# A change to a kernel

A Trainium2 kernel in raw Bass. Each change is traced through the code before it is run; then its result is given, and at the end why.

## The inputs

From the reference program:

~~~python
D_MODEL = 1024
BATCH = 1
SEQ = 1024
DEPTH = 1
MLA_HEADS = 8
MLA_NOPE = 64
MLA_ROPE = 32
MLA_V = 64
MLA_QK = MLA_NOPE + MLA_ROPE
MLA_Q_RANK = 256
MLA_KV_RANK = 128
RET_HEADS = 4
RET_DK = 64
RET_DV = 128
CHUNK = 128
Q_BLOCK = 128
D_FF = 4 * D_MODEL
ROPE_BASE = 10000.0
EPS = 1e-5
MLA_WIDTH = MLA_HEADS * MLA_V
RET_WIDTH = RET_HEADS * RET_DV
MIX_WIDTH = MLA_WIDTH + RET_WIDTH
ALPHA = (2.0 * DEPTH) ** 0.25
BETA = (8.0 * DEPTH) ** -0.25
IN_SPLITS = (MLA_Q_RANK, MLA_KV_RANK, MLA_ROPE,
             RET_HEADS * RET_DK, RET_HEADS * RET_DK, RET_WIDTH, RET_WIDTH)
IN_WIDTH = sum(IN_SPLITS)
IN_OFFSETS = tuple(int(v) for v in np.cumsum(IN_SPLITS)[:-1])
DEPTH_2 = 2
GRID_W = 64
CTX_LEN = 256
EPS_2 = 1e-6
A_WIDTH = D_MODEL // 2
A_CONV_W = 31
B_GROUPS = 4
B_WIDTH = D_MODEL // 2
B_GROUP_DIM = B_WIDTH // B_GROUPS
C_WIDTH = D_MODEL // 2
C_CONV_W = 3
HEAD_DIM = 64
N_Q_HEADS = (D_MODEL // 2) // HEAD_DIM
N_KV_HEADS = max(N_Q_HEADS // 4, 1)
WINDOW = 128
def setup_inputs(seed=0):
    out = dict(first_inputs(seed))
    for name, value in second_inputs(seed + 1).items():
        if name != "x":
            out[name + "_2"] = value
    return out
def setup_inputs(seed=0):
    import zlib
    import numpy as np
    out = dict(_drawn_inputs(seed))
    spreads = {}
    factors = {'ln_in_b': 2.671,
     'b_ada': 5.873,
     'mla_q_norm': 8.0,
     'w_uq': 7.744,
     'mla_kv_norm': 8.0,
     'ret_gn_g': 8.0,
     'ret_gn_b': 8.0,
     'ln1_b': 2.723,
     'ln2_b': 2.805,
     'ctx_2': 44.679,
     'c_ctx_2': 3.06,
     'e_norm_2': 8.0,
     'e_b_mod_2': 5.225,
     'e_a_conv_b_2': 8.0,
     'e_a_ln_g_2': 8.0,
     'e_a_ln_b_2': 8.0,
     'e_a_pw_b_2': 8.0,
     'o_norm_2': 7.707,
     'o_b_mod_2': 3.638,
     'o_sink_2': 8.0,
     'final_norm_2': 24.638}
    for name, (base, spread) in spreads.items():
        noise = np.random.default_rng([zlib.crc32(name.encode()), seed]).standard_normal(out[name].shape)
        drawn = base * np.exp(spread * noise) if base else spread * noise
        out[name] = __import__('jax').numpy.asarray(drawn.astype(out[name].dtype))
    for name, factor in factors.items():
        out[name] = (out[name] * factor).astype(out[name].dtype)
    return out
~~~

## The kernel

This version passes the check below. Parts that the changes do not touch are left out, as marked.

~~~python
from contextlib import ExitStack
import concourse.bass as bass
import numpy as np
from concourse import mybir
F32 = mybir.dt.float32
F32R = mybir.dt.float32r
BF16 = mybir.dt.bfloat16
I32 = mybir.dt.int32
ALU = mybir.AluOpType
ACT = mybir.ActivationFunctionType
AX = mybir.AxisListType
P = 128
D = 1024
KT = D // P
# ... lines 15 to 109 left out
def build_program(nc, A, out):
    ctx = ExitStack()
    with ctx:
# ... lines 113 to 117 left out
        def S(name):
            mine = named.setdefault(current[0], {})
            if name not in mine:
                mine[name] = banks_of_signals[current[0] % 2][len(mine)]
            return mine[name]
# ... lines 123 to 129 left out
        RAW = [at(f"RAW{s}", [P, KT, P], F32, 32 * kb + 4 * kb * s) for s in range(2)]
        WH = [at(f"WH{s}", [P, KT, P], F32R, 40 * kb + 4 * kb * s) for s in range(2)]
        WL = [at(f"WL{s}", [P, KT, P], F32R, 48 * kb + 4 * kb * s) for s in range(2)]
# ... lines 133 to 173 left out
        raw_used = [whole(f"raw_used{s}") for s in range(2)]
        w_split = [whole(f"w_split{s}") for s in range(2)]
# ... lines 176 to 178 left out
        w_high = whole("w_high")
# ... lines 180 to 192 left out
        def stage(name, progs, raw=None, units=0, dmas=(), per_unit=1):
            n_raw = sum(2 * n for n, _ in raw or [])
            stages.append(dict(name=name, progs=progs, raw=raw or [], r0=count["raw"], u0=count["unit"],
# ... lines 196 to 199 left out
        def info(name):
            return next(s for s in stages if s["name"] == name)
        def cols(w, c0):
            return lambda s, i: w[:, bass.ds(c0 + i * 256 + s * P, P)].rearrange("(k p) n -> p k n", p=P)
        def load_unit(sp, r2, s, src, view):
            need(sp, raw_used[s], r2)
            sp.dma_start(view, src).then_inc(raw_loaded[s], 16)
        def split_unit(pool, s, r2, u2):
            pool.wait_ge(raw_loaded[s], r2 * 16 + 16)
            need(pool, unit_done[s], u2)
            pool.sem_inc(split_begun, 1)
            pool.tensor_scalar(WH[s][:], RAW[s][:], 1.0, 0.0, ALU.mult, ALU.add).then_inc(w_high, 1)
            pool.wait_ge(w_high, u2 * 2 + s + 1)
            need(pool, w_split[s], u2)
            pool.tensor_tensor(WL[s][:], RAW[s][:], WH[s][:].bitcast(F32), ALU.subtract).then_inc(w_split[s], 1)
            pool.wait_ge(w_split[s], u2 + 1)
            pool.sem_inc(raw_used[s], 1)
        def split_one(pool, r, U, k):
            raw, hi, lo = RAW[r % 2][:, 0:k, :], WH[U % 2][:, 0:k, :], WL[U % 2][:, 0:k, :]
            pool.wait_ge(raw_loaded[r % 2], (r // 2) * 16 + 16)
            need(pool, unit_done[U % 2], U // 2)
            pool.tensor_scalar(hi, raw, 1.0, 0.0, ALU.mult, ALU.add).then_inc(w_high, 1)
            pool.wait_ge(w_high, U + 1)
            need(pool, w_split[U % 2], U // 2)
            pool.tensor_tensor(lo, raw, hi.bitcast(F32), ALU.subtract).then_inc(w_split[U % 2], 1)
            pool.wait_ge(w_split[U % 2], U // 2 + 1)
            pool.sem_inc(raw_used[r % 2], 1)
        def split_pairs(pool, r0, u0, n_pairs, per_unit):
            turns(pool, n_pairs, lambda i: [split_unit(pool, s, i * per_unit + r0 // 2, i + u0 // 2)
                                            for s in range(2)])
        def gemm_unit(pe, s, u2, T, acts, order=range(KT), ready=None, side=None):
# ... lines 231 to 233 left out
            pe.wait_ge(w_split[s], u2 + 1)
            need(pe, unit_freed[s], u2)
            for j, k in enumerate(order):
                if ready and k in ready:
                    pe.wait_ge(*ready[k])
                for part, i in ((WH, 0), (WH, 1), (WL, 0)):
                    first, last = j == 0 and part is WH and i == 0, j == KT - 1 and part is WL
# ... lines 241 to 245 left out
            if side and not ready:
                for k in range(KT):
                    for part, i in ((WH, 0), (WH, 1), (WL, 0)):
                        m = pe.matmul(M[s][:, 0:CTX], part[s][:, k, :], side[i][:, k, :],
                                      start=k == 0 and part is WH and i == 0, stop=k == KT - 1 and part is WL)
            m.then_inc(unit_done[s], 1)
        def lead_in(name, T, signal, tiles=range(KT), freed=None, side=None):
            def first_unit(pe):
# ... lines 254 to 256 left out
                gemm_unit(pe, 0, info(name)["u0"] // 2, T, (HH, HL),
                          [k for k in range(KT) if k not in ready] + list(tiles), ready, side)
            return first_unit
        def gemm_pairs(pe, u0, n_pairs, T, acts, led=False, side=None):
# ... lines 261 to 279 left out
        class Modulation:
# ... lines 281 to 293 left out
            def rows(self, dve, q):
# ... lines 295 to 309 left out
                dve.sem_inc(vec_used[g % 2], 1)
# ... lines 311 to 345 left out
        def start_sp(sp, r0):
# ... lines 347 to 352 left out
        def start_dve(dve):
            dve.memset(ONES[:], 1.0).then_inc(S("ones"), 1)
            dve.wait_ge(moved, info("start")["dma_end"])
# ... lines 356 to 370 left out
            for t in range(0, NT, 2):
                dve.tensor_scalar(XT[:, t, :], XT[:, t, :], MV[:, t, 0:1], RS[:, t:t + 1], ALU.subtract,
# ... lines 373 to 381 left out
            dve.sem_inc(ada_added, 1)
# ... lines 383 to 394 left out
            def low(f):
                dve.wait_ge(S("li_hi"), f + 1)
                dve.tensor_tensor(HL[:, f, :], T32L[f % 4][:], HH[:, f, :].bitcast(F32), ALU.subtract)\
                   .then_inc(S("li_lo"), 1)
            t32(0)
            for f in range(0, KT, 2):
                if f + 2 < KT:
                    t32(f + 2)
                low(f)
                low(f + 1)
            dve.wait_ge(S("li_lo"), KT)
            dve.sem_inc(ada_added, 1)
        def start_act(act):
            act.wait_ge(moved, info("start")["dma_end"])
# ... lines 409 to 501 left out
        def angles(dve, q, half):
# ... lines 503 to 505 left out
            def step(ins):
# ... lines 507 to 509 left out
            step(dve.tensor_copy(TURN[:], POSI[:, c]))
            step(dve.tensor_scalar(ang[:, c], TURN[:], vec(inv), None, ALU.mult))
            step(dve.tensor_scalar(TURN[:], ang[:, c], 1.0 / (2.0 * np.pi), MAGIC, ALU.mult, ALU.add))
            step(dve.tensor_scalar(TURN[:], TURN[:], -MAGIC, None, ALU.add))
            for part in TWO_PI_PARTS:
                step(dve.scalar_tensor_tensor(out=ang[:, c], in0=TURN[:], scalar=-part, in1=ang[:, c], op0=ALU.mult,
                                              op1=ALU.add))
            step(dve.tensor_scalar(ang[:, c], ang[:, c], PI_SAFE, -PI_SAFE, ALU.min, ALU.max))
# ... lines 518 to 536 left out
        def win_dve(dve):
            u0 = info("win")["u0"]
# ... lines 539 to 564 left out
        def win_act(act):
            u0 = info("win")["u0"]
# ... lines 567 to 588 left out
        def win_pe(pe):
            u0 = info("win")["u0"]
# ... lines 591 to 607 left out
        def win_sp(sp, r0):
            for j in range(4):
                load_unit(sp, (r0 + j) // 2, j % 2, win_unit(j), RAW[j % 2][:])
# ... lines 611 to 613 left out
            for j in range(16):
                if 2 <= j < 10:
                    sp.dma_start(SPILL[:, j - 2, :], X[:, j - 2, :]).then_inc(x_spilled, 16)
                if j >= 4:
                    load_unit(sp, (r0 + j) // 2, j % 2, win_unit(j), RAW[j % 2][:])
# ... lines 619 to 622 left out
        def win_pool(pool):
            r0, u0 = info("win")["r0"], info("win")["u0"]
            for j in range(16):
                if j < 2:
                    pool.wait_ge(ada_added, j + 1)
                split_one(pool, r0 + j, u0 + j, KT)
# ... lines 629 to 673 left out
        def rpre_dve(dve):
# ... lines 675 to 679 left out
            dve.wait_ge(moved, info("rpre")["dma_end"])
# ... lines 681 to 730 left out
        def ret_dve(dve):
# ... lines 732 to 767 left out
            for h in range(RET_HEADS):
                for c in range(NT):
                    o = VT[:, c, h * P:(h + 1) * P]
                    q = 4 * c + h
                    dve.tensor_scalar(o, o, MV[:, q, 0:1], RS[:, q:q + 1], ALU.subtract, ALU.mult)\
# ... lines 773 to 777 left out
            for h in range(RET_HEADS):
# ... lines 779 to 781 left out
                dve.tensor_tensor(HL[:, 4 + h, :], RG[:, h, :], HH[:, 4 + h, :].bitcast(F32),
                                  ALU.subtract).then_inc(S("ret_lo"), 1)
# ... lines 784 to 824 left out
        def ret_pool(pool):
            pool.wait_ge(moved, info("ret")["dma_end"])
# ... lines 827 to 846 left out
            for n, ((hi, lo), src) in enumerate(parts):
                pool.wait_ge(mla_split, n + 2)
                pool.tensor_tensor(lo, src, hi.bitcast(F32), ALU.subtract).then_inc(mla_split, 1)
# ... lines 850 to 853 left out
        causal, before = MASKS[:, P:2 * P], MASKS[:, 2 * P:3 * P]
# ... lines 855 to 902 left out
        def spread(pe, j):
            take(pe)
            if j == 0:
                pe.wait_ge(moved, info("mla")["dma_end"])
# ... lines 907 to 1034 left out
        def rope_rows(pe, h, high):
            j = h // 2
            if j == 0:
                pe.wait_ge(*((S("ml_rope_first"), 32) if high else (S("ml_rope_in0"), 32)))
# ... lines 1039 to 1042 left out
        def mla_act(act):
            def high(tiles, j, src, done):
# ... lines 1045 to 1047 left out
            def q_high(j):
                act.wait_ge(*((S("ml_qp"), j) if j else (mla_lead, 1)))
                high(QHT, j, M[1] if j else G[0], S("ml_qhi"))
            def k_high(j):
                act.wait_ge(*((S("ml_kp"), j) if j else (mla_lead, 2)))
                high(KHT, j, M[1] if j else G[1], S("ml_khi"))
            def v_high(j):
# ... lines 1055 to 1062 left out
                act.sem_inc(S("ml_free"), 1)
# ... lines 1064 to 1066 left out
            def put_row(h, c):
# ... lines 1068 to 1071 left out
                act.sem_inc(S("ml_free"), 1)
            def chunk(h, c):
# ... lines 1074 to 1097 left out
                act.sem_inc(S("ml_num"), 1)
# ... lines 1099 to 1140 left out
        def mla_dve(dve):
            def low(tiles, highs, j, src, ready, done):
                for odd in range(2):
                    b = (2 * j + odd) % 4
                    dve.wait_ge(ready, 2 * j + odd + 1)
                    dve.tensor_tensor(tiles[b][0:NOPE, :], src[64 * odd:64 * odd + 64, :],
                                      highs[b][0:NOPE, :].bitcast(F32), ALU.subtract).then_inc(done, 1)
                if j:
                    dve.wait_ge(done, 2 * j + 2)
                    dve.sem_inc(S("ml_free"), 1)
            def q_low(j):
                low(QLT, QHT, j, M[1] if j else G[0], S("ml_qhi"), S("ml_qlo"))
            def k_low(j):
                low(KLT, KHT, j, M[1] if j else G[1], S("ml_khi"), S("ml_klo"))
            def rope_plain(r):
# ... lines 1156 to 1159 left out
                if r:
                    dve.wait_ge(S("ml_rot"), 3 * r + 1)
                    dve.sem_inc(S("ml_free"), 1)
            def rope_swapped(r):
# ... lines 1164 to 1166 left out
                dve.sem_inc(S("ml_free"), 1)
                dve.tensor_tensor(QROT[:], QROT[:], QTMP[:], ALU.add).then_inc(S("ml_rot"), 1)
            def rope_low(r):
                dve.wait_ge(S("ml_qrh"), r + 1)
                dve.tensor_tensor(QR[r][1][:], QROT[:], QR[r][0][:].bitcast(F32), ALU.subtract).then_inc(S("ml_qr"), 1)
# ... lines 1172 to 1182 left out
            def normal(j):
# ... lines 1184 to 1186 left out
                dve.sem_inc(S("ml_free"), 1)
            def out_low(j):
                dve.wait_ge(S("ml_outh"), j + 1)
                dve.tensor_tensor(HL[:, j, :], NUM[j][:], HH[:, j, :].bitcast(F32), ALU.subtract).then_inc(S("ml_out"), 1)
# ... lines 1191 to 1227 left out
        def mla_pool(pool):
            r = slice(NOPE, MLA_QK)
            pool.wait_ge(mla_split, N_SPLIT)
            for b in range(4):
# ... lines 1232 to 1235 left out
                pool.tensor_tensor(KLT[b][r, :], KR[r, :], KHT[b][r, :].bitcast(F32), ALU.subtract).then_inc(S("ml_kr"), 1)
# ... lines 1237 to 1267 left out
        def out_part(pe, f, ks, ready=None):
            U, s = info("oout")["u0"] + f, f % 2
            if ks[0] == 0:
                pe.wait_ge(w_split[s], U // 2 + 1)
                need(pe, unit_freed[s], U // 2)
            for k in ks:
                if ready and k >= 4:
                    pe.wait_ge(S(ready), k - 3)
                for part, moving in ((WH, HH), (WH, HL), (WL, HH)):
                    for n in range(2):
                        m = pe.matmul(G[s][:, 512 * n:512 * n + 512], part[s][:, k, :],
                                      moving[:, k, 512 * n:512 * n + 512], start=(k == 0 and part is WH and moving is HH),
                                      stop=(k == KT - 1 and part is WL))
            if ks[-1] == KT - 1:
                m.then_inc(unit_done[s], 1)
        def turn_stage(tag, att, tile0, gate, tmp):
# ... lines 1284 to 1296 left out
            def dve_(dve):
# ... lines 1298 to 1303 left out
                def low(j):
                    dve.wait_ge(S(tag + "_hi"), j + 1)
                    dve.tensor_tensor(HL[:, tile0 + j, :], tmp[j % 2][:], HH[:, tile0 + j, :].bitcast(F32),
                                      ALU.subtract).then_inc(S(tag + "_lo"), 1)
                gated(0)
                gated(1)
                for j in range(2, 4):
                    low(j - 2)
                    gated(j)
                low(2)
                low(3)
# ... lines 1315 to 1323 left out
        def out_stage(name, w, X_, gate, led):
# ... lines 1325 to 1333 left out
            def dve_(dve):
                u0 = info(name)["u0"]
# ... lines 1336 to 1348 left out
            def act_(act):
                u0 = info(name)["u0"]
# ... lines 1351 to 1356 left out
            def pe_(pe):
                for i in range(1, 4):
                    for s in range(2):
                        gemm_unit(pe, s, i + info(name)["u0"] // 2, SEQ, (HH, HL))
# ... lines 1361 to 1424 left out
        def wf_U(i):
            return info("wf")["u0"] + i
# ... lines 1427 to 1429 left out
        def wf_sp(sp, r0):
            for i, (kind, c, f, n) in enumerate(WF):
                r = r0 + i
# ... lines 1433 to 1435 left out
                load_unit(sp, r // 2, r % 2, src.rearrange("(k p) n -> p k n", p=P),
                          RAW[r % 2][:, 0:4 if kind == "b" else 8, :])
# ... lines 1438 to 1446 left out
        def wf_pool(pool):
            r0 = info("wf")["r0"]
            pool.wait_ge(mla_values, N_PAIR)
            for i, (kind, c, f, n) in enumerate(WF):
                split_one(pool, r0 + i, wf_U(i), 4 if kind == "b" else 8)
        def wf_unit(pe, i):
            kind, c, f, n = WF[i]
            U, s = wf_U(i), wf_U(i) % 2
            if kind == "o":
                need(pe, unit_freed[s], U // 2 - 1)
                if i in (2, 3):
                    pe.wait_ge(w_high, U + 1)
                    for part, moving in ((WH, HH), (WH, HL), (WL, HH)):
                        if part is WL:
                            pe.wait_ge(w_split[s], U // 2 + 1)
                        for k in range(KT):
                            m = pe.matmul(G[s][:, wf_bank(i)], part[s][:, k, :], moving[:, k, half(n)],
                                          start=(k == 0 and part is WH and moving is HH), stop=(k == KT - 1 and part is WL))
                    m.then_inc(unit_done[s], 1)
                    return
                pe.wait_ge(w_split[s], U // 2 + 1)
            else:
                pe.wait_ge(w_split[s], U // 2 + 1)
# ... lines 1470 to 1475 left out
            for j, k in enumerate(order):
# ... lines 1477 to 1481 left out
                for part, moving in ((WH, hi), (WH, lo), (WL, hi)):
                    for h in ((0, 1) if n == 2 else (n,)):
                        m = pe.matmul(G[s][:, wf_bank(i) if kind == "o" else half(h)], part[s][:, k, :], moving[:, half(h)],
                                      start=(j == 0 and part is WH and moving is hi),
                                      stop=(j == len(order) - 1 and part is WL))
            m.then_inc(unit_done[s], 1)
        def wf_lead(pe):
            def products(s, k):
                for part, moving in ((WH, HH), (WH, HL), (WL, HH)):
                    m = pe.matmul(G[s][:, half(0)], part[s][:, k, :], moving[:, k, half(0)],
                                  start=(k == 4 and part is WH and moving is HH), stop=(k == 3 and part is WL))
                return m
            for s in range(2):
                pe.wait_ge(w_split[s], wf_U(s) // 2 + 1)
# ... lines 1496 to 1679 left out
        def wf_dve(dve):
            def freed(u):
                U = wf_U(WF_AT[u])
# ... lines 1683 to 1702 left out
            def feed_low(u):
# ... lines 1704 to 1706 left out
                dve.tensor_tensor(FLT[k][:, cc], T2[a % 2][:, cc], FHT[k][:, cc].bitcast(F32), ALU.subtract)\
# ... lines 1708 to 1735 left out
            def low(f, h):
                dve.wait_ge(S("l1_hi"), KT * h + f + 1)
                dve.tensor_tensor(HL[:, f, half(h)], HT[f % 2][:], HH[:, f, half(h)].bitcast(F32), ALU.subtract)\
# ... lines 1739 to 1763 left out
            for f in range(1, KT):
                scaled("l1", f, 0)
                low(f - 1, 0)
# ... lines 1767 to 1769 left out
            low(KT - 1, 0)
# ... lines 1771 to 1779 left out
            for f in range(1, KT):
                scaled("l1", f, 1)
                low(f - 1, 1)
                evict_ff(("b", 0, f - 1, 0))
            low(KT - 1, 1)
# ... lines 1785 to 1794 left out
            def en_low(f, h):
                dve.wait_ge(S("en_hi"), KT * h + f + 1)
                dve.tensor_tensor(HL[:, f, half(h)], ET[f % 2][:], HH[:, f, half(h)].bitcast(F32), ALU.subtract)\
# ... lines 1798 to 1814 left out
            def context_low():
                for i in range(2):
                    dve.wait_ge(S("cx_hi"), i + 1)
                    dve.tensor_tensor(HLC[:, 4 * i:4 * i + 4, :], TCX[i][:], HHC[:, 4 * i:4 * i + 4, :].bitcast(F32),
                                      ALU.subtract).then_inc(S("cx_lo"), 1)
# ... lines 1820 to 1872 left out
            en_scaled(0, 1)
            for f in range(1, KT):
                en_scaled(f, 1)
                en_low(f - 1, 1)
            en_low(KT - 1, 1)
        stage("wf", dict(lead=wf_lead, act=wf_act, pe=wf_pe, dve=wf_dve, sp_free=wf_sp, pool=wf_pool),
              raw=[(len(WF) // 2, None)], units=len(WF))
        VB, GB = at("VB", [P, 4, SEQ], F32, 0), at("GB", [P, 4, SEQ], F32, 16 * kb)
        VBC, GBC, GAC = [Z(n, [P, 4, CTX], F32, 4 * i) for i, n in enumerate(("VBC", "GBC", "GAC"))]
        GA = Z("GA", [P, 4, SEQ], F32, 12)
        ACC, ACCC = Z("ACC", [P, SEQ], F32, 28), Z("ACCC", [P, CTX], F32, 32)
        UC = Z("UC", [P, 4, CTX + 2 * PAD], F32, 52)
        U = Z("U", [P, 4, SEQ + 2 * PAD], F32, 57)
        SG, SGC = Z("SG", [P, SEQ], F32, 73.5), Z("SGC", [P, CTX], F32, 77.5)
        xe_out = whole("xe_out")
        def ein_first(pe):
            u0 = info("ein")["u0"]
            for s in range(2):
                pe.wait_ge(w_split[s], u0 // 2 + 1)
                pe.wait_ge(unit_freed[s], u0 // 2)
            pe.wait_ge(S("cx_lo"), 2)
            for n in range(2):
                for k in range(KT):
                    pe.wait_ge(S("en_lo"), KT * n + k + 1)
                    for s in range(2):
                        for part, a, b in ((WH, HH, HHC), (WH, HL, HLC), (WL, HH, HHC)):
                            first, last = k == 0 and part is WH and a is HH, k == KT - 1 and part is WL
                            m = pe.matmul(G[s][:, half(n)], part[s][:, k, :], a[:, k, half(n)], start=first, stop=last)
                            if n == 0:
                                m = pe.matmul(M[s][:, 0:CTX], part[s][:, k, :], b[:, k, :], start=first, stop=last)
                        if n and k == KT - 1:
                            m.then_inc(unit_done[s], 1)
                if n == 0:
                    en_sum_pe(pe, 1)
        ein_cols = [x for j in range(4) for x in (512 + P * j, P * j)] + \
            [1536 + P * j for j in range(4)] + [2048 + P * j for j in range(4)] + [1024 + P * j for j in range(4)]
        def conv(dve, a, b):
            for q in range(a, b):
                j, k = divmod(q, CONV_W)
                wk = V[:, VEC["conv_w"] + j * CONV_W + k:VEC["conv_w"] + j * CONV_W + k + 1]
                if k == 0:
                    dve.wait_ge(S("ein_u"), 1 + j + 1)
                    if j:
                        dve.wait_ge(S("ein_cv"), 2 * j)
                for i, (u, acc, T) in enumerate(((U, ACC, SEQ), (UC, ACCC, CTX))):
                    tap = S(("ein_tap", "ein_ctap")[i])
                    if q:
                        dve.wait_ge(tap, q)
                        if i == 0:
                            dve.wait_ge(S("ein_ctap"), q)
                    if k == 0:
                        dve.tensor_scalar(acc[:], u[:, j, k:k + T], wk, vec("conv_b", j), ALU.mult, ALU.add)\
                           .then_inc(tap, 1)
                    else:
                        dve.scalar_tensor_tensor(out=acc[:], in0=u[:, j, k:k + T], scalar=wk, in1=acc[:], op0=ALU.mult,
                                                 op1=ALU.add).then_inc(tap, 1)
                if k == CONV_W - 1:
                    for i, (u, acc, T) in enumerate(((U, ACC, SEQ), (UC, ACCC, CTX))):
                        dve.wait_ge(S(("ein_tap", "ein_ctap")[i]), q + 1)
                        dve.tensor_copy(u[:, j, 0:T], acc[:]).then_inc(S("ein_cv"), 1)
        def ein_dve(dve):
            u0 = info("ein")["u0"]
            for u, T in ((U, SEQ), (UC, CTX)):
                dve.memset(u[:, :, 0:PAD], 0.0).then_inc(S("ein_pad"), 1)
                dve.memset(u[:, :, PAD + T:2 * PAD + T], 0.0).then_inc(S("ein_pad"), 1)
            dve.wait_ge(S("ein_pad"), 4)
            dve.sem_inc(S("ein_u"), 1)
            step = 0
            for j in range(4):
                unit_ready(dve, u0 + 2 * j + 1)
                dve.wait_ge(unit_freed[0], u0 // 2 + j + 1)
                dve.tensor_tensor(U[:, j, PAD:PAD + SEQ], G[1][:], SG[:], ALU.mult).then_inc(S("ein_m"), 1)
                dve.tensor_tensor(UC[:, j, PAD:PAD + CTX], M[1][:, 0:CTX], SGC[:], ALU.mult).then_inc(S("ein_m"), 1)
# ... lines 1946 to 1954 stand in the diff
                for j in range(4):
                    dve.scalar_tensor_tensor(out=u[:, j, 0:T], in0=M[i][:, :T], scalar=-1.0 / (4 * P),
                                             in1=u[:, j, 0:T], op0=ALU.mult, op1=ALU.add).then_inc(S("ef_cen"), 1)
            for i, (u, acc, sq, T) in enumerate(sums_of):
                for j in range(1, 4):
                    dve.wait_ge(S("ef_sq"), 4 * i + j + 1)
                    if j > 1:
                        dve.wait_ge(S("ef_acc"), 3 * i + j - 1)
                    dve.tensor_tensor(acc[:], sq[0][:] if j == 1 else acc[:], sq[j][:], ALU.add)\
                       .then_inc(S("ef_acc"), 1)
        ein_wh = whole("ein_high")
        def ein_high(act, i):
            r, U_ = info("ein")["r0"] + i, info("ein")["u0"] + i
            if 4 <= i < 20:
                act.wait_ge(raw_loaded[r % 2], (r // 2) * 16 + 16)
                act.wait_ge(unit_done[U_ % 2], U_ // 2)
# ... lines 1971 to 1990 stand in the diff
            for j in range(4):
                unit_ready(act, u0 + 2 * j)
                if j:
                    act.wait_ge(S("ein_u"), j + 1)
                act.activation(SG[:], G[0][:], ACT.Sigmoid).then_inc(S("ein_a"), 1)
                act.activation(SGC[:], M[0][:, 0:CTX], ACT.Sigmoid).then_inc(S("ein_a"), 1)
                n += 2
                act.wait_ge(S("ein_a"), n)
                act.sem_inc(unit_freed[0], 1)
                if j == 0:
                    for f in (0, 4):
                        act.dma_start(SPILL[:, f:f + 4, :], X[:, f:f + 4, :]).then_inc(xe_out, 16)
                ein_high(act, 2 * j + 2)
                ein_high(act, 2 * j + 3)
            act.wait_ge(xe_out, 32)
            act.dma_start(FW[:], A["e_b_fw"].rearrange("g d e -> d g e")).then_inc(fw_in, 16)
            act.dma_start(DFTD[:], A["dft_d"]).then_inc(fw_in, 16)
            for j in range(12):
                U_ = u0 + 8 + j
                unit_ready(act, U_)
                f = ACT.Copy if j < 4 else ACT.Silu
                act.activation((VB, GB, GA)[j // 4][:, j % 4, :], G[U_ % 2][:], f).then_inc(S("ein_a"), 1)
                act.activation((VBC, GBC, GAC)[j // 4][:, j % 4, :], M[U_ % 2][:, 0:CTX], f).then_inc(S("ein_a"), 1)
                n += 2
                act.wait_ge(S("ein_a"), n)
                act.sem_inc(unit_freed[U_ % 2], 1)
                ein_high(act, 10 + j)
            val_act(act)
        def ein_pe(pe):
            with pe.Fori(1, 10) as i:
                for s in range(2):
                    gemm_unit(pe, s, i + info("ein")["u0"] // 2, SEQ, (HH, HL), side=(HHC, HLC))
            val_pe(pe)
        def ein_src(j):
            return A["e_w_in"][:, ein_cols[j]:ein_cols[j] + P].rearrange("(k p) n -> p k n", p=P)
        stage("ein", dict(lead=ein_first, act=ein_act, dve=ein_dve, pool=ein_pool,
                          pe=ein_pe),
              raw=[(1, lambda s, i, j=j: ein_src(2 * j + s)) for j in range(10)], units=20)
        N_FOLD = 5
        VP_, VQ_ = Z("EVP", [P, N_FOLD, 512], F32, 80), Z("EVQ", [P, N_FOLD, 512], F32, 112)
        VPC, VQC = Z("VPC", [P, 2, 512], F32, 36), Z("VQC", [P, 2, 512], F32, 44)
        FW, DFTD = Z("FW", [P, 4, P], F32, 33), Z("DFTD", [P, 256], F32, 35)
        PQ, VD = Z("PQ", [P, 4, 2, P], F32, 99), Z("VD", [P, 4, 3 * P], F32, 73.5)
        EVT = [Z(f"EVT{s}", [P, 256], F32, 90 + s) for s in range(2)]
        EV = [Z(f"EV{s}", [P, 512], F32, 28 + 2 * s) for s in range(2)]
        YB = [Z("YB0", [P, SEQ], F32, 32), Z("YB1", [P, SEQ], F32, 122)]
        YBC, EVC = Z("YBC", [P, 4, CTX], F32, 140), Z("EVC", [P, 512], F32, 138)
        AR, ARC = Z("AR", [P, SEQ], F32, 28), Z("ARC", [P, CTX], F32, 32)
        ASQ = [Z(f"ASQ{s}", [P, SEQ], F32, 128 + 4 * s) for s in range(4)]
        ASQC = [Z(f"ASQC{s}", [P, CTX], F32, 122 + s) for s in range(4)]
        FOUR = RAW[0][:].rearrange("p k n -> p (k n)").rearrange("p (t n) -> p t n", t=2)
        ODD = [RAW[1][:].rearrange("p k n -> p (k n)"), Z("ODD1", [P, SEQ], F32, 107)[:]]
        TWO, DFC = Z("TWO", [P, 512], F32, 94), Z("DFC", [P, 2, CTX], F32, 92)
        tab_loaded = whole("tab_loaded")
        fw_in, xc_back, x_late = whole("fw_in"), whole("xc_back"), whole("x_late")
        sums_of = ((U, AR, ASQ, SEQ), (UC, ARC, ASQC, CTX))
        N_VAL = N_FOLD + 2
        FOLD = [("four", 0), ("four", 1), ("odd", 0), ("odd", 1), ("two", 0)]
        DFT = [("a", t) for t in range(N_FOLD)] + [("b", t) for t in range(4)] + [("c", 0), ("c", 1), ("b", 4)]
        N_PW = 4
        def val_tile(t):
            if t < N_FOLD:
                return (VB, VP_, VQ_, t)
            return VBC, VPC, VQC, t - N_FOLD
        def val_rows(t, g):
            if t >= N_FOLD:
                rows = VBC[:, g, t - N_FOLD:t - N_FOLD + 2 * P - 1:2]
                return rows, rows
            kind, i = FOLD[t]
            if kind == "four":
                rows = VB[:, g, 4 * P * i:4 * P * i + 4 * P - 3:4]
                return rows, rows
# ... lines 2063 to 2077 stand in the diff
                    for i in range(n):
                        m = pe.matmul(dst[:, i * w:(i + 1) * w], ONES[:], u[:, j, i * w:(i + 1) * w], start=(j == 0),
                                      stop=(j == 3))
            return m
        def val_pe(pe):
            u0 = info("ein")["u0"]
            pe.wait_ge(fw_in, 32)
            for s in range(2):
                pe.wait_ge(unit_freed[s], u0 // 2 + 10)
            pe.wait_ge(S("ein_cv"), 6)
            mean_sums(pe, range(3))
            for q in range(2):
                for g in range(4):
                    m = pe.matmul(G[q][:, g * P:(g + 1) * P], DFTD[:, q * P:(q + 1) * P], FW[:, g, :], start=True,
                                  stop=True)
            m.then_inc(S("val_pq"), 1)
            pe.wait_ge(S("val_pqs"), 2)
            for t in range(N_VAL):
                if t >= 2:
                    pe.wait_ge(S("val_v"), 2 * (t - 1))
                if t == 2:
                    pe.wait_ge(S("ein_cv"), 8)
                    mean_sums(pe, [3]).then_inc(S("ef_mean"), 1)
                    pe.wait_ge(S("val_d"), 8)
                    pe.wait_ge(S("val_s"), 8)
                for g in range(4):
                    ps, (even, odd) = G[t % 2][:, g * 256:(g + 1) * 256], val_rows(t, g)
                    if even is odd:
                        m = pe.matmul(ps, even, PQ[:, g, :, :].rearrange("p a b -> p (a b)"), start=True, stop=True)
                    else:
                        pe.matmul(ps[:, 0:P], even, PQ[:, g, 0, :], start=True, stop=True)
                        m = pe.matmul(ps[:, P:2 * P], odd, PQ[:, g, 1, :], start=True, stop=True)
                m.then_inc(S("val_p"), 1)
            pe.wait_ge(S("ef_acc"), 6)
            ones_sum(pe, M[1], SEQ, [AR])
            ones_sum(pe, M[0], CTX, [ARC])
        def val_act(act):
            act.wait_ge(S("val_pq"), 1)
            for q in range(2):
                act.activation(PQ[:, :, q, :], G[q][:, 0:512].rearrange("p (g n) -> p g n", n=P), ACT.Copy,
                               scale=float(SEQ) ** -0.5).then_inc(S("val_pqs"), 1)
            for t in range(N_VAL):
                _, vp, vq, tt = val_tile(t)
                act.wait_ge(S("val_p"), t + 1)
                both_ = G[t % 2][:].rearrange("p (g q n) -> p g q n", g=4, q=2)
                for q, vv in enumerate((vp, vq)):
                    act.activation(vv[:, tt, :].rearrange("p (g n) -> p g n", n=P), both_[:, :, q, :], ACT.Copy,
                                   scale=1.0 if t < N_FOLD else float(SEQ // CTX) ** 0.5).then_inc(S("val_v"), 1)
                for i, j in ([], [], [(0, 0)], [(0, 1), (0, 2)], [(0, 3)], [(1, 0), (1, 1)], [(1, 2), (1, 3)])[t]:
                    u, _, sq, T = sums_of[i]
                    act.wait_ge(S("ef_cen"), 4 * i + j + 1)
                    act.activation(sq[j][:], u[:, j, 0:T], ACT.Square).then_inc(S("ef_sq"), 1)
        def ef_bank(par, g):
            return (G, M)[g // 2][par][:, 512 * (g % 2):512 * (g % 2) + 512]
        def ef_sp(sp, r0):
            load_unit(sp, r0 // 2, 0, A["dft_four"].rearrange("(t p) n -> p t n", p=P), FOUR)
            load_unit(sp, r0 // 2, 1, A["dft_odd"][0:P, :], ODD[0])
            gate(sp, current[0])
            sp.dma_start(ODD[1], A["dft_odd"][P:2 * P, :]).then_inc(tab_loaded, 16)
            sp.dma_start(TWO[:], A["dft_two"]).then_inc(tab_loaded, 16)
            sp.dma_start(DFC[:].rearrange("p t n -> p (t n)"), A["dft_c"]).then_inc(tab_loaded, 16)
            r0 += 2
            for j in range(N_PW):
                load_unit(sp, (r0 + j) // 2, j % 2, A["e_a_pw_w"][:, j * P:(j + 1) * P].rearrange("(k p) n -> p k n", p=P),
                          RAW[j % 2][:, 0:4, :])
        def ef_pe(pe):
            r0 = info("ef")["r0"]
            def transform(kind, t):
                if kind == "c":
                    if t == 0:
                        pe.wait_ge(S("ef_y"), 2)
                    for g in range(4):
                        for q, vv in enumerate((VPC, VQC)):
# ... lines 2151 to 2156 left out
                if kind == "a":
                    if t in (0, 2):
                        pe.wait_ge(raw_loaded[t // 2], 16 * (r0 // 2 + 1))
# ... lines 2160 to 2173 left out
                elif kind == "b" and t in (1, 2):
                    m.then_inc(raw_used[t - 1], 1)
            for u in DFT:
                transform(*u)
            r0 += 2
            for j in range(N_PW):
                pe.wait_ge(raw_loaded[j % 2], 16 * ((r0 + j) // 2 + 1))
# ... lines 2181 to 2185 left out
                for k in range(4):
                    for n in range(2):
                        pe.matmul(G[j % 2][:, n * 512:(n + 1) * 512], RAW[j % 2][:, k, :],
# ... lines 2189 to 2191 left out
                for k in range(4):
                    m = pe.matmul(M[j % 2][:, 0:CTX], RAW[j % 2][:, k, :], UC[:, k, 0:CTX], start=(k == 0), stop=(k == 3))
                m.then_inc(raw_used[j % 2], 1)
# ... lines 2195 to 2227 left out
        def ef_dve(dve):
# ... lines 2229 to 2262 left out
            r0 = info("ef")["r0"] + 2
            for j in range(N_PW):
                dve.wait_ge(raw_used[j % 2], (r0 + j) // 2 + 1)
# ... lines 2266 to 2271 left out
                dve.tensor_tensor(HL[:, j, :], GA[:, j, :], HH[:, j, :].bitcast(F32), ALU.subtract)\
                   .then_inc(S("ep_part"), 1)
                dve.tensor_tensor(HLC[:, j, :], GAC[:, j, :], HHC[:, j, :].bitcast(F32), ALU.subtract)\
                   .then_inc(S("ep_part"), 1)
                dve.wait_ge(S("ep_part"), 2 * j + 2)
                dve.sem_inc(S("ep_lo"), 1)
        def ef_pool(pool):
            for n, g in enumerate((0, 1, None, 2, 3)):
# ... lines 2280 to 2282 left out
                if g is None:
                    pool.tensor_tensor(HLC[:, 4:8, :], YBC[:], HHC[:, 4:8, :].bitcast(F32), ALU.subtract)\
                        .then_inc(S("ef_lo"), 1)
                else:
                    pool.tensor_tensor(HL[:, 4 + g, :], YB[g % 2][:], HH[:, 4 + g, :].bitcast(F32), ALU.subtract)\
# ... lines 2288 to 2290 left out
        EO = [(f, n) for n in range(2) for f in range(KT)]
# ... lines 2292 to 2300 left out
        def eo_U(i):
            return info("eo")["u0"] + i
        def eo_unit(pe, i, ready=None):
            f, n = EO[i]
            U_, s = eo_U(i), i % 2
            pe.wait_ge(w_split[s], U_ // 2 + 1)
            need(pe, unit_freed[s], U_ // 2)
            order = list(range(KT)) if ready is None else list(range(4, KT)) + list(range(4))
            for j, k in enumerate(order):
                if ready and k < 4:
                    pe.wait_ge(S(ready), k + 1)
                for part, a, b in ((WH, HH, HHC), (WH, HL, HLC), (WL, HH, HHC)):
                    first, last = j == 0 and part is WH and a is HH, j == KT - 1 and part is WL
# ... lines 2314 to 2325 left out
        def eo_pe(pe):
# ... lines 2327 to 2333 left out
            for j in range(2):
                i = len(EO) + j
                U_, s = eo_U(i), i % 2
                if j == 0:
                    pe.wait_ge(S("ck_lo"), 1)
                pe.wait_ge(w_split[s], U_ // 2 + 1)
                pe.wait_ge(unit_freed[s], U_ // 2)
                for k in range(KT):
                    for part, a in ((WH, HHC), (WH, HLC), (WL, HHC)):
                        m = pe.matmul(G[s][:, 0:CTX], part[s][:, k, :], a[:, k, :], start=(k == 0 and part is WH and a is HHC),
                                      stop=(k == KT - 1 and part is WL))
# ... lines 2345 to 2351 left out
        def eo_dve(dve):
# ... lines 2353 to 2379 left out
            def low(f, n):
                dve.wait_ge(S("on_hi"), KT * n + f + 1)
                dve.tensor_tensor(HL[:, f, half(n)], T32H[f % 2][:], HH[:, f, half(n)].bitcast(F32), ALU.subtract)\
                   .then_inc(S("on_lo"), 1)
            dve.wait_ge(moved, info("ef")["dma_end"])
# ... lines 2385 to 2397 left out
            low(0, 0)
# ... lines 2399 to 2405 left out
            for f in (2, 4):
                scaled(f, 0)
                low(f - 1, 0)
                scaled(f + 1, 0)
                low(f, 0)
# ... lines 2411 to 2413 left out
            low(5, 0)
            dve.wait_ge(S("ck_hi"), 1)
            dve.tensor_tensor(HLC[:], T32C[:], HHC[:].bitcast(F32), ALU.subtract).then_inc(S("ck_lo"), 1)
# ... lines 2417 to 2419 left out
            low(6, 0)
            low(7, 0)
# ... lines 2422 to 2427 left out
            for f in range(1, KT):
                scaled(f, 1)
                low(f - 1, 1)
            low(KT - 1, 1)
        def eo_act(act):
# ... lines 2433 to 2435 left out
            def square(f, n):
                U_ = eo_U(KT * n + f)
                act.wait_ge(unit_freed[U_ % 2], U_ // 2 + 1)
# ... lines 2439 to 2491 left out
            U_ = eo_U(len(EO) + 1)
            act.wait_ge(unit_freed[U_ % 2], U_ // 2 + 1)
            act.sem_inc(S("ck_v"), 1)
# ... lines 2495 to 2498 left out
        def eo_sp(sp, r0):
            for i, (f, n) in enumerate(EO + [(0, 2), (1, 2)]):
                w, c0 = (A["o_w_in"], O_K + P * f) if n == 2 else (A["e_w_out"], P * f)
                load_unit(sp, (r0 + i) // 2, i % 2, w[:, c0:c0 + P].rearrange("(k p) n -> p k n", p=P), RAW[i % 2][:])
        stage("eo", dict(lead=eo_first, act=eo_act, pe=eo_pe, dve=eo_dve, sp_free=eo_sp), raw=[(len(EO) // 2 + 1, None)],
              units=len(EO) + 2)
        def odd_first(pe):
            u0 = info("odd")["u0"]
            for n in range(2):
                for s in range(2):
                    if n == 0:
                        pe.wait_ge(w_split[s], u0 // 2 + 1)
                        pe.wait_ge(unit_freed[s], u0 // 2)
                    for k in range(KT):
                        if s == 0 and (n or k == 0):
                            pe.wait_ge(S("on_lo"), KT + k + 1 if n else KT)
                        for part, a in ((WH, HH), (WH, HL), (WL, HH)):
                            m = pe.matmul(G[s][:, half(n)], part[s][:, k, :], a[:, k, half(n)],
                                          start=(k == 0 and part is WH and a is HH), stop=(k == KT - 1 and part is WL))
# ... lines 2518 to 2549 left out
        def odd_freed(eng, j):
            U_ = info("odd")["u0"] + j
            eng.wait_ge(unit_freed[U_ % 2], U_ // 2 + 1)
        def odd_pe(pe):
            u2 = info("odd")["u0"] // 2
# ... lines 2555 to 2572 left out
        def odd_act(act):
            u0 = info("odd")["u0"]
# ... lines 2575 to 2577 left out
            def high(j):
# ... lines 2579 to 2587 left out
            high(0)
            act.wait_ge(S("ov_tr"), 1)
            high(1)
            act.wait_ge(S("oj_lo"), 1)
            act.activation(WVT[:].rearrange("p t n -> p (t n)"), M[1][:], ACT.Copy).then_inc(S("ov_out"), 1)
            for j in range(3, 6):
                evict(j, OQ[j - 2])
                high(j - 1)
            for j in range(6, 22, 2):
# ... lines 2597 to 2601 left out
                if j == 6:
                    high(5)
# ... lines 2604 to 2623 left out
        def odd_dve(dve):
            u0 = info("odd")["u0"]
            dve.memset(SX[:, :, 0:1], 0.0).then_inc(S("odd_z"), 1)
            dve.memset(SX[:, :, SEQ + 1:SEQ + 2], 0.0).then_inc(S("odd_z"), 1)
            def low(j):
                src, hi, lo = split_parts(j)
                dve.wait_ge(S("oj_hi"), j + 1)
                dve.tensor_tensor(lo[:], src[:], hi[:].bitcast(F32), ALU.subtract).then_inc(S("oj_lo"), 1)
            dve.wait_ge(win_in, 48)
            for i in range(5):
                rope_dve(dve, "or", i, OK[:] if i == 0 else OQ[i - 1][:], WC[:], WS[:], OTMP[:])
                for j in ((0, 1) if i == 0 else (i + 1,)):
                    low(j)
            for j in range(8):
# ... lines 2638 to 2644 left out
                dve.sem_inc(unit_freed[1], 1)
                if j >= 4:
                    three_taps(dve, j - 4)
        def odd_sp(sp, r0):
            low, high = slice(0, 64), slice(64, P)
            def move(dst, dst_rows, src, src_rows, signal):
                sp.dma_start(dst[dst_rows, :].bitcast(F32), src[src_rows, :].bitcast(F32)).then_inc(signal, 16)
            def out_of(j):
                sp.wait_ge(S("oj_lo"), j + 1)
                moved_j = S(f"oj_moved{j % 2}")
                if j < 2:
                    for two in ((KH2, KL2), (KCH2, KCL2))[j]:
                        move(two[1], high, two[0], high, moved_j)
                        move(two[1], low, two[0], high, moved_j)
                else:
                    move(QA[j + 2], high, QA[j - 2], high, moved_j)
                    move(QA[j + 2], low, LO[j - 2], high, moved_j)
            def into(j):
                n = 64 + 32 * (j // 2) if j >= 2 else 64
                sp.wait_ge(S(f"oj_moved{j % 2}"), n)
                if j < 2:
                    for two in ((KH2, KL2), (KCH2, KCL2))[j]:
                        move(two[0], high, two[0], low, S("oj_last"))
                else:
                    move(QA[j - 2], high, LO[j - 2], low, S("oj_last"))
            for j in range(26):
                view = RAW[j % 2][:]
# ... lines 2672 to 2676 left out
                if kind == "q":
                    sp.wait_ge(raw_used[j % 2], (r0 + j) // 2)
# ... lines 2679 to 2684 left out
                else:
                    load_unit(sp, (r0 + j) // 2, j % 2, A["o_w_in"][:, c0:c0 + P].rearrange("(k p) n -> p k n", p=P),
# ... lines 2687 to 2697 left out
        def wa_pool(pool):
            for j in range(4):
                pool.tensor_scalar(HH[:, j, :], CB[:, j, :], 1.0, 0.0, ALU.mult, ALU.add).then_inc(oc_hi, 1)
                pool.wait_ge(oc_hi, j + 1)
                pool.tensor_tensor(HL[:, j, :], CB[:, j, :], HH[:, j, :].bitcast(F32), ALU.subtract).then_inc(oc_lo, 1)
# ... lines 2703 to 2774 left out
        def wa_dve(dve):
            dve.tensor_scalar(NSINK[:], vec("sink", 0, N_Q), -1.0, None, ALU.mult).then_inc(S("wa_nsink"), 1)
            dve.wait_ge(S("wa_nsink"), 1)
            def smax(i):
# ... lines 2779 to 2785 left out
                if h == N_Q - 1:
                    dve.wait_ge(S("wa_neg"), i + 1)
                    dve.tensor_tensor(WSINK[:, n % 2, :], WNEG[:, n % 2, :], NSINK[:], ALU.subtract)\
# ... lines 2789 to 2848 left out
        def st_first(pe):
            for f in range(KT):
                U_ = info("oout")["u0"] + f
                pe.wait_ge(unit_freed[U_ % 2], U_ // 2 + 1)
# ... lines 2853 to 2864 left out
        def st_dve(dve):
# ... lines 2866 to 2868 left out
            dve.wait_ge(moved, info("wa")["dma_end"])
# ... lines 2870 to 2903 left out
        def _(sp):
            for n, st in enumerate(stages):
# ... lines 2906 to 2909 left out
                if "sp_free" in st["progs"]:
                    st["progs"]["sp_free"](sp, st["r0"])
                    continue
                r = st["r0"]
                for n_pairs, src in st["raw"]:
                    if n_pairs == 1:
                        for s in range(2):
                            load_unit(sp, r // 2, s, src(s, 0), RAW[s][:])
                    else:
                        def pair(i, r=r, src=src):
                            for s in range(2):
                                load_unit(sp, i + r // 2, s, src(s, i), RAW[s][:])
# ... lines 2922 to 2924 left out
        def _(pool):
            for n, st in enumerate(stages):
# ... lines 2927 to 2934 left out
                elif st["units"]:
                    split_pairs(pool, st["r0"], st["u0"], st["units"] // 2, st["per_unit"])
# ... lines 2937 to 2990 left out
~~~

## The check

Each version is built for the chip and then run in the instruction-level simulator with its race detector on. The run must end, and the outputs must be finite and agree with the reference within bounds. A version can fail by a data race, a semaphore race, a deadlock, NaN or inf, wrong values, a read of memory that it has not written, or a refusal by the build. The simulator fills memory that was never written with NaN and refuses most reads of bytes that still belong to an earlier tile.

## Change 1, to the kernel above

~~~diff
--- before.py
+++ after.py
@@ -1946,9 +1946,19 @@
                 dve.wait_ge(S("ein_m"), 2 * j + 2)
                 dve.sem_inc(S("ein_u"), 1)
                 dve.sem_inc(unit_freed[1], 1)
+                if j:
+                    ein_low(dve, 2 * j + 3)
                 if j < 3:
-                    conv(dve, step, step + 14)
-                    step += 14
+                    conv(dve, step, step + 7)
+                    ein_low(dve, 2 * j + 4)
+                    conv(dve, step + 7, step + 12)
+                    step += 12
+            for i in range(10, 20):
+                conv(dve, step, step + 7)
+                ein_low(dve, i)
+                if i < 14:
+                    val_fold(dve, i - 10)
+                step += 7
             conv(dve, step, 4 * CONV_W)
             dve.wait_ge(S("ef_mean"), 1)
             for i, (u, _, _, T) in enumerate(sums_of):
@@ -1971,20 +1981,19 @@
                 act.activation(WH[U_ % 2][:], RAW[r % 2][:], ACT.Copy).then_inc(ein_wh, 1)
         def ein_pool(pool):
             r0, u0 = info("ein")["r0"], info("ein")["u0"]
-            for i in range(20):
-                r, U_ = r0 + i, u0 + i
-                if i < 4:
-                    split_one(pool, r, U_, KT)
-                    continue
+            for i in range(4):
+                split_one(pool, r0 + i, u0 + i, KT)
+            for i in range(4, 20):
                 pool.wait_ge(ein_wh, i - 3)
                 pool.sem_inc(w_high, 1)
-                pool.wait_ge(w_split[U_ % 2], U_ // 2)
-                pool.tensor_tensor(WL[U_ % 2][:], RAW[r % 2][:], WH[U_ % 2][:].bitcast(F32), ALU.subtract)\
-                    .then_inc(w_split[U_ % 2], 1)
-                pool.wait_ge(w_split[U_ % 2], U_ // 2 + 1)
-                pool.sem_inc(raw_used[r % 2], 1)
-                if 10 <= i < 14:
-                    val_fold(pool, i - 10)
+        def ein_low(dve, i):
+            r, U_ = info("ein")["r0"] + i, info("ein")["u0"] + i
+            dve.wait_ge(ein_wh, i - 3)
+            dve.wait_ge(w_split[U_ % 2], U_ // 2)
+            dve.tensor_tensor(WL[U_ % 2][:], RAW[r % 2][:], WH[U_ % 2][:].bitcast(F32), ALU.subtract)\
+               .then_inc(w_split[U_ % 2], 1)
+            dve.wait_ge(w_split[U_ % 2], U_ // 2 + 1)
+            dve.sem_inc(raw_used[r % 2], 1)
         def ein_act(act):
             u0 = info("ein")["u0"]
             n = 0
@@ -2063,15 +2072,15 @@
             first, step = (2 * P * i + 1, 2) if kind == "odd" else (2, 4)
             at_ = P * i if kind == "odd" else 2 * P
             return VB[:, g, first:first + step * (P - 1) + 1:step], VD[:, g, at_:at_ + P]
-        def val_fold(pool, j):
-            pool.wait_ge(S("ein_m"), 8)
-            pool.wait_ge(S("ein_a"), 9 + 2 * j)
+        def val_fold(dve, j):
+            dve.wait_ge(S("ein_m"), 8)
+            dve.wait_ge(S("ein_a"), 9 + 2 * j)
             for at_, n, first, step in ((0, 2 * P, 1, 2), (2 * P, P, 2, 4)):
                 low = VB[:, j, first:first + step * (n - 1) + 1:step]
                 high = VB[:, j, SEQ - first:SEQ - first - step * (n - 1) - 1:-step]
-                pool.tensor_tensor(VD[:, j, at_:at_ + n], low, high, ALU.subtract).then_inc(S("val_d"), 1)
-                pool.wait_ge(S("val_d"), 2 * j + 1 + at_ // (2 * P))
-                pool.tensor_tensor(low, low, high, ALU.add).then_inc(S("val_s"), 1)
+                dve.tensor_tensor(VD[:, j, at_:at_ + n], low, high, ALU.subtract).then_inc(S("val_d"), 1)
+                dve.wait_ge(S("val_d"), 2 * j + 1 + at_ // (2 * P))
+                dve.tensor_tensor(low, low, high, ALU.add).then_inc(S("val_s"), 1)
         def mean_sums(pe, tiles):
             for j in tiles:
                 for dst, u, n, w in ((M[0], U, 2, 512), (M[1], UC, 1, CTX)):
~~~

### Trace

1. Hunks in order.
   - `ein_dve`: adds `ein_low(dve, 2*j+3)` for j ≥ 1, splits each 14-tap `conv` call into 7 + 5 taps around `ein_low(dve, 2*j+4)`, and adds a loop i = 10..19 of 7 taps, `ein_low` and four `val_fold` calls.
   - `ein_pool` / `ein_low`: Pool keeps `split_one` for units 0..3 and only waits `ein_wh` and increments `w_high` for 4..19. The WL subtraction, the `w_split` increment and the `raw_used` increment move to the Vector queue.
   - `val_fold`: same operands (VB, VD) and semaphores (`val_d`, `val_s`), Vector engine in place of Pool.

2. Is every unit 4..19 split once and in order? j=0 gives 4; j=1 gives 5, then 6; j=2 gives 7, then 8; j=3 gives 9 only, since `j < 3` fails. The new loop gives 10..19. That is sixteen calls, ascending, matching the sixteen `ein_wh` increments under `if 4 <= i < 20`. `ein_high` runs as 2..9 in the first loop (2 and 3 are empty) and 10..21 in the second (20 and 21 are empty).

3. Does the convolution still cover 4·31 = 124 taps? `step` is 0, 12, 24 and then 36. Ten trips of 7 reach 106, and `conv(dve, step, 4 * CONV_W)` does 106..123. Calls abut: [0,7), [7,12), [12,19), and so on up to [99,106). At j=2, q=31 is feature tile 1, k=0: it waits `ein_u` ≥ 3, given after j=1, and `ein_cv` ≥ 2, given by the copies at q=30. The accumulator chain stays guarded by `dve.wait_ge(tap, q)`, whatever stands between calls.

4. Can the Vector queue now block the work it waits for? First trip: `ein_low(4)` waits `ein_wh` ≥ 1.
   - ScalarE reaches `ein_high(4)` at its j=1, after unit 2 and `ein_u` ≥ 2.
   - Vector raised `ein_u` to 2 and `unit_freed[1]` before the convolution.
   - Unit 2 needs `w_split[0]` from Pool's `split_one` of i=2, and `unit_freed[0]` from ScalarE's j=0.
   - RAW for r=4 needs `raw_used[0]` from Pool's i=2. None of these waits on a later Vector instruction.

5. Middle trips. At j=1 Vector wants unit 3, split by Pool. `ein_low(5)` needs `ein_high(5)`, hence unit 3 done, which it already is. `ein_low(6)` needs ScalarE's j=2: unit 4, whose WL came from `ein_low(4)`, and `ein_u` ≥ 3, just given. At j=2 Vector wants unit 5, split by `ein_low(5)`; `ein_low(7)` needs unit 5; `ein_low(8)` needs unit 6, split by `ein_low(6)`. At j=3 Vector wants unit 7, split by `ein_low(7)`, and `ein_low(9)` follows unit 7. Each dependency reaches backward by two units.

6. Last trips: `ein_low(10+j)` waits for `ein_high(10+j)`, which follows ScalarE's eviction of unit 8+j, whose WL is `ein_low(8+j)`, already issued. `ein_low(19)` needs unit 17. `val_pe` starts after all units and waits `ein_cv` ≥ 6 and 8; Vector waits `ef_mean` only after the last tap. No cycle appears among the printed waits.

7. Could WL be overwritten while TensorE reads it? `ein_low(i)` follows `dve.wait_ge(ein_wh, i - 3)`, and ScalarE increments that after `act.wait_ge(unit_done[U_ % 2], U_ // 2)`, so unit i−2 has finished. In the other direction, ScalarE rewrites WH for i+2 only after unit i is done, which required the subtraction's `w_split`. The WH read is therefore finished.

8. RAW: ScalarE waited `raw_loaded` before raising `ein_wh`, so Vector sees landed data through that chain. Release comes after `dve.wait_ge(w_split[U_ % 2], U_ // 2 + 1)`, a completion wait, and then `dve.sem_inc(raw_used[r % 2], 1)`. The next load and the tables that `ef_sp` places in RAW pass through `need(sp, raw_used[s], r2)`.

9. Two engines now increment `w_split` and `raw_used`; can they interleave? For slot 0, with base u0/2, Pool takes w_split to base+2 with i=2, and `ein_low(4)` waits `U_ // 2` = base+2 before its own increment. For `raw_used[0]`, Pool's i=2 increment admits the load of r=4, which raises `raw_loaded`, which ScalarE awaits before `ein_wh`; Vector's increment comes after that. Slot 1 is the same with i=3 and 5. Both handovers are ordered.

10. Pool may now run ahead. Its `w_high` increments still number sixteen, each after `ein_wh`. In the eo stage, which has no Pool program of its own, the printed `split_unit` waits `raw_loaded`, `unit_done` and `w_split`, which include the Vector increments. `ef_pool`'s waits are left out in part, as is the code between stages, so nothing is concluded from them.

11. Does `val_fold` on Vector meet live bytes? VD lies at Z offset 73.5 to 79.5, over SG (73.5–77.5) and SGC (77.5–78.5). Vector's last reads of these are the multiplications counted by `ein_m`, and `dve.wait_ge(S("ein_m"), 8)` waits for all eight. The Trainium skill's Vector page says same-engine order alone does not make a read-after-write safe; here, where the write follows the reads, a semaphore wait stands between. ScalarE's SG writes preceded those multiplications.

12. VB read: for j=0 the value 9 is eight sigmoids plus the first VB copy; for j=3, 15. `ein_low(10+j)` just before also depends on ScalarE's own `ein_a` wait for that pair. The in-place add follows `dve.wait_ge(S("val_d"), ...)` with 2j+1 and 2j+2, met only by the subtraction just issued. Low columns 1,3..511 and high 1023..513 are disjoint; the second fold uses 2,6..510 and 1022..514. TensorE reads them after `val_d` and `val_s` reach 8; its earlier rows use columns divisible by 4.

13. Operands: all in SBUF, full partitions, fp32 inputs with a float32r output as in the passing `HL` subtractions on Vector. The reversed step of −2 or −4 elements stays inside the row. Both tensor inputs start at partition 0, so the different-quadrant hazard of the Trainium skill's Vector page is absent. The arithmetic is the same fp32 subtraction and addition.

14. Names: `ein_low` and `val_fold` are defined in the enclosing function and called only when stage programs run. No new semaphore name or buffer is added, so no space sum changes.

15. Forecast: a pass. The riskiest new access is Vector's WL write and RAW read while Pool has moved on; `dve.wait_ge(ein_wh, i - 3)` closes its start, and the `w_split` wait before `raw_used` closes its end. What remains is the unseen stage-boundary code, on which no fault can be rested.

Verdict before the run: it passes the check (chance of passing: 88 in 100).

### Result

The version passed the check.

## Why change 1 passed

A near version failed with a semaphore race:

~~~text
SemaphoreRace: DVE (I-7015) increments semaphore 225:w_high from 156 to 157 and is not ordered after Pool (I-2408)'s wait for it >= 156, which can be met by Pool (I-2406) (incremented it to 156) and also by this update: on hardware the wait may pass after either.
~~~

From that version to this one:

~~~diff
--- before.py
+++ after.py
@@ -1984,8 +1984,10 @@
             for i in range(4):
                 split_one(pool, r0 + i, u0 + i, KT)
+            for i in range(4, 20):
+                pool.wait_ge(ein_wh, i - 3)
+                pool.sem_inc(w_high, 1)
         def ein_low(dve, i):
             r, U_ = info("ein")["r0"] + i, info("ein")["u0"] + i
             dve.wait_ge(ein_wh, i - 3)
-            dve.sem_inc(w_high, 1)
             dve.wait_ge(w_split[U_ % 2], U_ // 2)
             dve.tensor_tensor(WL[U_ % 2][:], RAW[r % 2][:], WH[U_ % 2][:].bitcast(F32), ALU.subtract)\
~~~

The easiest place to break was the shared counter `w_high`. Every unit must add one, because `split_one` waits `pool.wait_ge(w_high, U + 1)` before subtracting from the high part, and the eo stage's `split_unit` waits on the same running count.

The near version put `dve.sem_inc(w_high, 1)` in `ein_low`. The message names that increment, 156 to 157, against Pool's wait for 156, which Pool had itself raised. The only Pool-to-Vector handover of the counter in these lines is from unit 3 to unit 4 of ein, so the wait is `split_one`'s for i=3 and the increment is `ein_low(4)`'s. Unit 4 uses slot 0: its chain through `raw_used[0]`, `raw_loaded`, `ein_wh` and `unit_done` leads back to Pool's i=2. None of it follows the i=3 wait or the increment which that wait counted, so Vector's increment could stand in for the unfinished high part.

In this version Pool runs `pool.wait_ge(ein_wh, i - 3)` and then `pool.sem_inc(w_high, 1)`, after its own i=3 wait in its own stream. The sixteen increments therefore cannot meet that wait early, and the total stays right. The rule behind the message: an increment that could meet a wait meant for another increment must be ordered after that wait or after the increments which the wait counted.

On a chip. No chip run of this version is shown, and a pass in the simulator leaves that open.

The trace in hindsight. The forecast was right. One detail is false, without effect on the verdict: step 13 gives a float32r output for all the moved operations, which holds for `WL` alone, since `val_fold` writes `VD` and `VB`, both declared `F32`. The nearest step is 10, which counts the sixteen `w_high` increments that stay on Pool "each after `ein_wh`" but does not ask why they must stay there. Step 9 tests the handover of `w_split` and `raw_used` between two engines, where the chains through i=2 and i=3 close it; `w_high` got no such test, and step 15 names the WL write as the riskiest access instead. The recounts agree: calls 4 to 19 once each, taps 0 to 123, folds waiting 9 to 15. Steps 8 and 10 lean on `need`, whose body is left out, and step 10 left the stage boundary open; the pass settles that for the simulator.

To carry over. When work moves to another engine but a running semaphore count is also waited on by the old engine, check that each moved increment is ordered, for every earlier wait it could meet, after that wait or after the increments which the wait counted, or that the increment stays in the waiting engine's stream.
